# A change to a kernel

A Trainium2 kernel in Tile. Each change is traced through the code before it is run; then its result is given, and at the end why.

## The inputs

From the reference program:

~~~python
D_MODEL = 1024
BATCH = 1
SEQ = 256
DEPTH = 2
N_A = DEPTH // 2
N_B = DEPTH - N_A
H_A = 4
DK_A = D_MODEL // H_A
DV_A = 2 * DK_A
WIDTH_A = H_A * DV_A
CHUNK = 128
ROPE_BASE_A = 10000.0
H_B = 16
QK_NOPE = 128
QK_ROPE = 64
V_HEAD = 128
Q_LORA = 768
KV_LORA = 512
WIDTH_B = H_B * V_HEAD
Q_BLOCK = 128
ROPE_BASE_B = 10000.0
IN_A = H_A * DK_A * 2 + WIDTH_A + WIDTH_A
IN_B = Q_LORA + WIDTH_B
DEEPNORM_ALPHA = (2.0 * DEPTH) ** 0.25
DEEPNORM_BETA = (8.0 * DEPTH) ** -0.25
DEPTH_2 = 1
CHUNK_2 = 64
D_RNN = 1024
RNN_BLOCKS = 16
RNN_BLOCK_DIM = D_RNN // RNN_BLOCKS
CONV_WIDTH = 4
LRU_C = 8.0
N_HEADS = 16
N_KV_HEADS = 4
HEAD_DIM = 64
D_ATTN = N_HEADS * HEAD_DIM
D_KV = N_KV_HEADS * HEAD_DIM
IDX_HEADS = 8
IDX_DIM = 64
TOPK_MAX = 256
D_FF = 4 * D_MODEL
N_BRANCHES = 2
EPS = 1e-6
SPLITS = (D_RNN, D_RNN, D_ATTN, D_KV, D_KV, IDX_HEADS * IDX_DIM, IDX_DIM, IDX_HEADS, N_BRANCHES * D_MODEL)
_drawn_inputs = setup_inputs
def setup_inputs(seed=0):
    out = dict(first_inputs(seed))
    for name, value in second_inputs(seed + 1).items():
        if name != "x":
            out[name + "_2"] = value
    return out
def setup_inputs(seed=0):
    import zlib
    import numpy as np
    out = dict(_drawn_inputs(seed))
    spreads = {}
    factors = {'b_q_norm': 8.0,
     'kv_norm': 8.0,
     'norm1_w_2': 3.254,
     'rg_ba_2': 8.0,
     'rg_bx_2': 8.0,
     'q_norm_w_2': 8.0,
     'k_norm_w_2': 8.0,
     'idx_k_norm_w_2': 4.378,
     'gate_b_2': 8.0,
     'norm2_w_2': 3.208}
    for name, (base, spread) in spreads.items():
        noise = np.random.default_rng([zlib.crc32(name.encode()), seed]).standard_normal(out[name].shape)
        drawn = base * np.exp(spread * noise) if base else spread * noise
        out[name] = __import__('jax').numpy.asarray(drawn.astype(out[name].dtype))
    for name, factor in factors.items():
        out[name] = (out[name] * factor).astype(out[name].dtype)
    return out
~~~

## The kernel

This version passes the check below. Parts that the changes do not touch are left out, as marked.

~~~python
import numpy as np
import concourse.bass as bass
import concourse.tile as tile
from concourse import mybir
F32 = mybir.dt.float32
F32R = mybir.dt.float32r
BF16 = mybir.dt.bfloat16
AF = mybir.ActivationFunctionType
ALU = mybir.AluOpType
AX = mybir.AxisListType
P = 128
S = 256
D = 1024
ALPHA = 4.0 ** 0.25
NEG = -1.0e30
GONE = -3.0e38
RAW_BUFS = 4
W_BUFS = 8
AHEAD = 7
T2_BUFS = 13
LAG_A = 7
LAG_B = 6
LAG_C = 6
DEFER_S = 2
DEFER_O = 4
DEC_AT = 3
ON_DVE = {}
WARM = 8
OPENING = ((0, 1), (1, 1), (2, 2), (4, 2), (6, 2))
STEPS = ("w0 w1 b x0 x1 x2 x3 g0 z0 g1 x4 a z1 g2 x5 a z2 g3 x6 a z3 g4 x7 a z4 g5 a z5 g6 a z6 g7 a "
         "G00 z7 r a G01 a G10 G11 O00 O01 O10 O11").split()
A_ORDER = [("av", "ag", "aq", "ak")] + [("aq", "ak", "av", "ag")] * 3
def ar(a, b):
    return np.arange(a, b)
def head_pairs():
    return [(8 * (p // 4) + p % 4, 8 * (p // 4) + 4 + p % 4) for p in range(8)]
def plan():
    L = []
    def add(name, arr, k0, nk, cols):
        L.append((name, arr, k0, nk, np.asarray(cols)))
    for h in range(4):
        for nm in A_ORDER[h]:
# ... lines 43 to 46 left out
            else:
                o = h * 512 + (4096 if nm == "ag" else 2048)
                first = nm == "av" and h == 0
                for k0, nk in OPENING if first else ((0, 2), (2, 2), (4, 2), (6, 2)):
                    if first:
                        add("x", "xT", k0, nk, ar(0, 256))
                    add(nm, "a_in", k0, nk, ar(o, o + 512))
    for k in range(16):
        add("ao", "a_out", k, 1, ar(0, 1024))
# ... lines 56 to 61 left out
    for g in range(4):
        for pr in range(2):
            h0 = 4 * g + 2 * pr
            add("bqr", "uq", 0, 6, np.concatenate(
                [ar(hh * 192 + 128, hh * 192 + 192) for hh in (h0, h0 + 1)]))
        for pr in range(2):
            h0 = 4 * g + 2 * pr
            for hh in (h0, h0 + 1):
                add("bqn", "uq", 0, 6, ar(hh * 192, hh * 192 + 128))
# ... lines 71 to 90 left out
    for c in range(2):
        cols = np.concatenate([ar(oq + h * 64, oq + h * 64 + 64) for pr in prs[4 * c:4 * c + 4] for h in pr])
        for j in range(4):
            add("cq", "c_in", 2 * j, 2, cols)
# ... lines 95 to 109 left out
    def ff_in(g):
        if g == 0:
            for j in range(4):
                add("fi", "ff_in", 2 * j, 2, ar(0, 512))
        else:
            for m in ff_group(g):
                add("fi", "ff_in", 0, 8, ar(m * 128, m * 128 + 128))
# ... lines 117 to 123 left out
NFG = 15
def ff_group(g):
    return range(4) if g == 0 else range(2 * g + 2, 2 * g + 4)
ROWS = [("lng0", 1024), ("lnb0", 1024), ("qn", 768), ("kvn", 512), ("lng1", 1024), ("lnb1", 1024),
        ("norm1", 1024), ("idxn", 64), ("qkn", 128), ("gb00", 512), ("gb10", 512), ("gb01", 512),
        ("gb11", 512), ("norm2", 1024)]
NTA = 512 + 1024
NTB = 512 + 384
NTC = 384
ROW_IDX = sum(r[1] for r in ROWS[:7])
HALF = (slice(0, 64), slice(64, 128))
CT = ((0, slice(0, 128)), (1, slice(128, 384)))
class Piece:
    def __init__(self, h, l, nk, n):
        self.h = h[:, :nk * n].rearrange("p (k n) -> p k n", k=nk)
        self.l = l[:, :nk * n].rearrange("p (k n) -> p k n", k=nk)
        self.nk = nk
        self.n = n
def body(ctx, nc, tc, wpk, tabs, cols, rows, wab, xtok, out, start="A", stop="C"):
    PS = bass.MemoryType.PSUM
    big = ctx.enter_context(tc.tile_pool(name="big", bufs=1))
    t2p = ctx.enter_context(tc.tile_pool(name="t2p", bufs=T2_BUFS))
    rowp = ctx.enter_context(tc.tile_pool(name="rowp", bufs=6))
    smp = ctx.enter_context(tc.tile_pool(name="smp", bufs=12))
    rawp = ctx.enter_context(tc.tile_pool(name="rawp", bufs=RAW_BUFS))
    wp = ctx.enter_context(tc.tile_pool(name="wp", bufs=W_BUFS))
    accp = ctx.enter_context(tc.tile_pool(name="accp", bufs=4, space=PS))
    trp = ctx.enter_context(tc.tile_pool(name="trp", bufs=2, space=PS))
    attp = ctx.enter_context(tc.tile_pool(name="attp", bufs=2, space=PS))
    dma = nc.sync.dma_start
    V = nc.vector
    A = nc.scalar
    G = nc.gpsimd
    mm = nc.tensor.matmul
    def acc():
        return accp.tile([P, 512], F32, tag="acc", name="acc")
    def tr():
        return trp.tile([P, 512], F32, tag="tr", name="tr")
    def att():
        return attp.tile([P, 512], F32, tag="att", name="att")
    def t2():
        return t2p.tile([P, 512], F32, tag="t2", name="t2")
    def t2r():
        return t2p.tile([P, 512], F32R, tag="t2", name="t2r")
    def sm():
        return smp.tile([P, 16], F32, tag="sm", name="sm")
    def urgent(fn, *args):
        with tc.high_priority():
            fn(*args)
    def transpose(dst, src):
        nc.tensor.transpose(dst, src, ident)
    pieces = plan()
    first = 0
    if start != "A":
        mark = {"B": "bql", "C": "ci0"}[start]
        first = next(i for i, p in enumerate(pieces) if p[0] == mark)
    offs = np.concatenate([[0], np.cumsum([p[3] * len(p[4]) for p in pieces])]) * P
    ready = []
    state = {"fetch": first, "take": first}
    spare = {}
    for name in ("ao", "bo"):
        i0 = next(i for i, p in enumerate(pieces) if p[0] == name)
        spare[i0 + 9] = "s4"
        spare[i0 + 10] = "s5"
    def split(h, l, src, copy=None):
        (copy or A.copy)(h, src)
        V.tensor_sub(l, src, h.bitcast(F32))
    def fetch():
        i = state["fetch"]
        state["fetch"] += 1
        name, _, k0, nk, cs = pieces[i]
        w = nk * len(cs)
        if i < 2 * len(OPENING) and w <= 512:
            raw = t2()
        else:
            raw = rawp.tile([P, 1024], F32, tag="raw", name="raw")
        dma(raw[:, :w], wpk[int(offs[i]):int(offs[i + 1])].rearrange("(p c) -> p c", p=P))
        if name == "x":
            d = slice(k0 * 256, k0 * 256 + w)
            split(xTh[:, d], xTl[:, d], raw[:, :w])
            ready.append((name, None))
            return
        if i in spare:
            hl = big.tile([P, 2048], F32R, tag=spare[i], name="whl")
        else:
            hl = wp.tile([P, 2048], F32R, tag="whl", name="whl")
        split(hl[:, :w], hl[:, 1024:1024 + w], raw[:, :w], V.tensor_copy if i % 6 in ON_DVE.get(name, ()) else None)
        ready.append((name, Piece(hl[:, :1024], hl[:, 1024:], nk, len(cs))))
        state["last"] = hl[:, 1024:1025].bitcast(F32)
    later = []
    def defer(n, fn):
        later.append([n, fn])
    def settle():
        while later:
            later.pop(0)[1]()
    def take(name):
        for item in later:
            item[0] -= 1
        while later and later[0][0] <= 0:
            later.pop(0)[1]()
        while state["fetch"] < min(state["take"] + 1 + AHEAD, len(pieces)):
            fetch()
        state["take"] += 1
        got, pc = ready.pop(0)
        assert got == name, (got, name)
        return pc
    def mm3(ps, ah, al, bh, bl, st, sp):
        mm(ps, lhsT=ah, rhs=bh, start=st, stop=False)
        mm(ps, lhsT=ah, rhs=bl, start=False, stop=False)
        mm(ps, lhsT=al, rhs=bh, start=False, stop=sp)
    def ftile(ps, pc, off, act):
        ah, al = act
        for k in range(pc.nk):
            w = slice(off, off + 128)
            mm3(ps, pc.h[:, k, w], pc.l[:, k, w], ah[:, k], al[:, k], k == 0, k == pc.nk - 1)
    def tpart(ps, pc, act, t, k0, first, last):
        ah, al = act
        tk = slice(t * 128, t * 128 + 128)
        for k in range(pc.nk):
            mm3(ps, ah[:, k0 + k, tk], al[:, k0 + k, tk], pc.h[:, k], pc.l[:, k],
                first and k == 0, last and k == pc.nk - 1)
    def tgemm(name, npieces, act, before=None):
        ps = [None, None]
        k0 = 0
        for i in range(npieces):
            if before:
                before(i)
            pc = take(name)
            for t in range(2):
                if i == 0:
                    ps[t] = acc()
                tpart(ps[t][:, :pc.n], pc, act, t, k0, i == 0, i == npieces - 1)
            k0 += pc.nk
        return ps
    def tfirst(groups, act, done):
        held = [[take(name) for _ in range(n)] for name, n in groups]
        for t in range(2):
            for gi, pcs in enumerate(held):
                ps = acc()
                for i, pc in enumerate(pcs):
                    tpart(ps[:, :pc.n], pc, act, t, i * pc.nk, i == 0, i == len(pcs) - 1)
                done(gi, t, ps)
    def proj(name, nk, act, lag, done):
        ah, al = act
        pcs = {}
        ps = {}
        for i in range(nk + lag):
            if i < nk:
                pcs[i] = take(name)
            for t, k in ((0, i), (1, i - lag)):
                if not 0 <= k < nk:
                    continue
                if k == 0:
                    ps[t] = [acc(), acc()]
                tk = slice(t * 128, t * 128 + 128)
                pc = pcs[k]
                for n in range(2):
                    c = slice(n * 512, n * 512 + 512)
                    mm3(ps[t][n], ah[:, k, tk], al[:, k, tk], pc.h[:, 0, c], pc.l[:, 0, c],
                        k == 0, k == nk - 1)
                if k == nk - 1:
                    urgent(done, t, ps[t])
    def transposed(src, k0, n, dst, t, scale=None):
        for g in range(0, n, 4):
            c = min(4, n - g)
            ps = tr()
            for i in range(c):
                transpose(ps[:, i * 128:i * 128 + 128], src[:, (g + i) * 128:(g + i + 1) * 128])
            sl = (slice(None), slice(k0 + g, k0 + g + c), slice(t * 128, t * 128 + 128))
            v = ps[:, :c * 128].rearrange("p (k n) -> p k n", k=c)
            h, l = dst[0][sl], dst[1][sl]
            if scale is None:
                split(h, l, v)
            else:
                A.activation(out=h, in_=v, func=AF.Copy, scale=scale)
                V.scalar_tensor_tensor(l, v, scale, h.bitcast(F32), op0=ALU.mult, op1=ALU.subtract)
    def stacked(src, dst, n):
        v = dst.rearrange("p (j k n) -> p j k n", j=2, k=n)
        for j in range(2):
            own, other = HALF[j], HALF[1 - j]
            A.copy(v[own, j], src[own])
            V.tensor_sub(v[other, j], src[own], v[own, j].bitcast(F32))
    def parts(st, j, i):
        n = st.shape[1] // 2
        return st[:, j * n + i * 128:j * n + i * 128 + 128]
    def half_product(ps, st, j, bh, bl, first=True):
        mm(ps, lhsT=st, rhs=bh, start=first, stop=False)
        mm(ps, lhsT=st[HALF[j]], rhs=bl[HALF[j]], start=False, stop=True)
    def rsqrt(dst, src, n, mul, add):
        tmp = sm()
        V.tensor_scalar(tmp[:, :n], src, mul, add, op0=ALU.mult, op1=ALU.add)
        G.tensor_tensor(dst, tmp[:, :n], mhalf[:, :n], op=ALU.pow)
    def load(dst, src):
        if "last" in state:
            V.tensor_copy(dst[:, 0:1], state["last"])
        dma(dst, src)
    def row(name):
        i = [r[0] for r in ROWS].index(name)
        o = sum(r[1] for r in ROWS[:i])
        w = ROWS[i][1]
        got = []
        for c in range(0, w, 512):
            n = min(512, w - c)
            r = rowp.tile([P, 512], F32, tag="row", name="row")
            load(r[:, :n], rows[:, o + c:o + c + n])
            got.append(r[:, :n])
        return got
    def hilo(tag, kt, parts=2):
        t = big.tile([P, parts * kt * 256], F32R, tag=tag, name=tag)
        v = t.rearrange("p (a k n) -> p a k n", a=parts, k=kt)
        return [v[:, i] for i in range(parts)]
    def flat(tag, n):
        return big.tile([P, n], F32, tag=tag, name=tag)
    def wide(ap, m):
        return ap.unsqueeze(1).to_broadcast([P, m, ap.shape[1]])
    ident = flat("ident", 128)
    tiny = flat("tiny", 160)
    mhalf = tiny[:, 0:16]
    V.memset(mhalf, -0.5)
    wz = big.tile([P, 512], BF16, tag="rowk", name="wz")
    V.memset(wz, 0.0)
    warm = acc()
    for _ in range(WARM):
        mm(warm, lhsT=wz[:, 0:128], rhs=wz, start=True, stop=True)
    if start == "A":
        xt = big.tile([P, 4096], F32R, tag="s0", name="s0")
        xTh, xTl = xt[:, :2048], xt[:, 2048:]
        xT = [v.rearrange("p (k n) -> p k n", k=8) for v in (xTh, xTl)]
        tab = flat("tab", NTA)
        cosA = tab[:, 0:256]
        sinA = tab[:, 256:512]
        decA = tab[:, 512:1536].rearrange("p (h n) -> p h n", h=4)
        oT = hilo("s1", 16, 1) + hilo("s2", 16, 1)
        def ropeA(name):
            ps = acc().rearrange("p (m n) -> p m n", m=2)
            for m in range(2):
                ftile(ps[:, m], take(name), 0, xT)
            a = t2().rearrange("p (m n) -> p m n", m=2)
            b = t2().rearrange("p (m n) -> p m n", m=2)
            r = t2().rearrange("p (m n) -> p m n", m=2)
# ... lines 364 to 370 left out
        def decayed(h, q, k):
            st = att()
            for kk in range(2):
                mm(st[:, 0:256], lhsT=k[:, kk, 0:128], rhs=q[:, kk, :], start=kk == 0, stop=kk == 1)
            for kk in range(2):
                mm(st[:, 256:384], lhsT=k[:, kk, 128:256], rhs=q[:, kk, 128:256],
                   start=kk == 0, stop=kk == 1)
            pt = t2()
            V.tensor_mul(pt[:, 0:256], st[:, 0:256], decA[:, h])
            V.tensor_mul(pt[:, 256:384], st[:, 256:384], decA[:, h, 0:128])
            hd[h]["pt"] = [t2r(), t2r()]
            split(*(p[:, :384] for p in hd[h]["pt"]), pt[:, :384])
        def retained(h):
            (ph, pl), v, us = (hd[h][n] for n in ("pt", "v", "us"))
            for t in range(2):
                o = att()
                for i in range(t + 1):
                    c = slice((t + i) * 128, (t + i) * 128 + 128)
                    mm3(o, ph[:, c], pl[:, c], *v[i], i == 0, i == t)
                s = sm()
# ... lines 391 to 396 left out
        def tables(i):
            if i == 0:
                load(tab[:, :512], tabs[:, 128:640])
            if i == DEC_AT:
                load(tab[:, 512:], tabs[:, 640:128 + NTA])
                load(ident, tabs[:, 0:128])
        hd = {}
        for h in range(4):
            d = hd[h] = {}
            for part in A_ORDER[h]:
# ... lines 407 to 411 left out
                elif part == "av":
                    vps = tgemm("av", 4 if h else len(OPENING), xT, None if h else (lambda i: take("x")))
                    d["v"] = [[t2r(), t2r()] for _ in range(2)]
                    for t in range(2):
                        split(*d["v"][t], vps[t])
                else:
                    gps = tgemm("ag", 4, xT, tables if h == 0 else None)
# ... lines 419 to 424 left out
            defer(DEFER_O, lambda h=h: retained(h))
    xs = flat("xs", 2048).rearrange("p (t n) -> p t n", t=2)
    def normal(xin, t, ps):
        z = [t2(), t2()]
        s = sm()
        for n in range(2):
            V.scalar_tensor_tensor(z[n], xin[n], ALPHA, ps[n], op0=ALU.mult, op1=ALU.add, accum_out=s[:, n:n + 1])
        nm, rs = s[:, 4:5], s[:, 6:7]
        V.tensor_scalar(nm, s[:, 0:1], s[:, 1:2], -1.0 / 1024.0, op0=ALU.add, op1=ALU.mult)
        junk = t2()
        for n in range(2):
            A.activation(out=junk, in_=z[n], func=AF.Square, bias=nm, accum_out=s[:, 2 + n:3 + n])
        return z, nm, rs, s
    def inverse(rs, s):
        V.tensor_scalar(s[:, 5:6], s[:, 2:3], s[:, 3:4], 1024.0 * 1e-5, op0=ALU.add, op1=ALU.add)
        G.tensor_tensor(rs, s[:, 5:6], mhalf[:, 0:1], op=ALU.pow)
    def times(rowt, c):
        for r in rowt:
            G.tensor_scalar(r, r, c, None, op0=ALU.mult)
    def halves(x, t):
        return [x[:, t, 0:512], x[:, t, 512:1024]]
    def finish():
        for t in range(2):
            dma(out[t * 128:t * 128 + 128, :], xs[:, t])
# ... lines 449 to 453 left out
        def norm0(t, ps):
            z, nm, rs, s = normal(halves(xs, t), t, ps)
            zg = [t2(), t2()]
            for n in range(2):
                V.scalar_tensor_tensor(zg[n], z[n], nm, g[n], op0=ALU.add, op1=ALU.mult)
            inverse(rs, s)
            for n, x in enumerate(halves(xs, t)):
                V.scalar_tensor_tensor(x, zg[n], rs, b[n], op0=ALU.mult, op1=ALU.add)
                transposed(x, 4 * n, 4, x1T, t)
# ... lines 463 to 465 left out
    else:
        dma(ident, tabs[:, 0:128])
        dma(xs, xtok)
        if start == "B":
            x1T = hilo("s0", 8)
            for t in range(2):
                transposed(xs[:, t], 0, 8, x1T, t)
    pcol = flat("pcol", 80)
    load(pcol, cols)
    cw = pcol[:, 0:32].rearrange("p (m j) -> p m j", m=8)
# ... lines 476 to 482 left out
    A.activation(out=e, in_=lam, func=AF.Abs)
    A.activation(out=e, in_=e, func=AF.Exp, scale=-1.0)
    V.tensor_scalar(q, e, 2.0, None, op0=ALU.add)
# ... lines 486 to 494 left out
    V.scalar_tensor_tensor(spl, ser, 2.0, spl, op0=ALU.mult, op1=ALU.add)
    V.tensor_scalar(spl2, spl, -8.0, None, op0=ALU.mult)
    V.tensor_scalar(spln, spl, 4.0, None, op0=ALU.mult)
    V.tensor_scalar(spl, spl, -4.0, None, op0=ALU.mult)
    if start in "AB":
        tab = flat("tab", NTA)
        load(tab[:, :NTB], tabs[:, 128 + NTA:128 + NTA + NTB])
        cosB = tab[:, 0:256]
        sinB = tab[:, 256:512]
        maskB = tab[:, 512:896]
        qT = hilo("s4", 6)
        latT = hilo("s5", 4)
        def rmsn(ps, w, dst, t):
            s = sm()
            y = t2()
            A.activation(out=y, in_=ps, func=AF.Square, accum_out=s[:, 0:1])
            rsqrt(s[:, 2:3], s[:, 0:1], 1, 1.0 / 512.0, 1e-6)
            V.scalar_tensor_tensor(y, ps, s[:, 2:3], w, op0=ALU.mult, op1=ALU.mult)
            transposed(y, 0, 4, dst, t)
# ... lines 514 to 530 left out
                V.tensor_add(s[:, 0:1], s[:, 0:1], s[:, 1:2])
                rsqrt(sq[:, t:t + 1], s[:, 0:1], 1, 192.0 / 768.0, 192e-6)
        tfirst([("bql", 4), ("bql", 4)], x1T, ql_done)
        w2 = row("kvn")
        ps = tgemm("blat", 4, x1T)
        with tc.high_priority():
            for t in range(2):
                rmsn(ps[t], w2[0], latT, t)
        def ropeB(ps, m, dst):
            n = m * 256
            rot = t2()
            for i in range(4):
                a, b = 32 * i, 32 * (i ^ 1)
                A.copy(rot[a:a + 32, :n], ps[b:b + 32, :n])
            q = t2()
            V.tensor_mul(q[:, :n].rearrange("p (m n) -> p m n", m=m), ps[:, :n].rearrange("p (m n) -> p m n", m=m),
                         wide(cosB, m))
            r3 = rot[:, :n].rearrange("p (m n) -> p m n", m=m)
            V.tensor_mul(r3, r3, wide(sinB, m))
            V.tensor_add(dst, q[:, :n], rot[:, :n])
        kr = flat("rowk", 256)
        ps = acc()
        ftile(ps[:, :256], take("bkr"), 0, x1T)
        ropeB(ps, 1, kr)
        krs = big.tile([P, 512], F32R, tag="khl", name="krs")
        krh, krl = krs[:, 0:256], krs[:, 256:512]
        split(krh, krl, kr)
        oT = hilo("s1", 16, 1) + hilo("s2", 16, 1)
        def head(j, qn, qhl, qr, qs, pr, kn, khl, pl):
            c = slice(j * 128, j * 128 + 128)
            ck = slice(j * 256, j * 256 + 256)
            pj = HALF[j]
            sc = att()
            mm(sc[:, 0:128], lhsT=qn[:, c], rhs=kn[:, c], start=True, stop=False)
            mm(sc[:, 0:128], lhsT=qr[pj, pr * 256:pr * 256 + 128], rhs=kr[pj, 0:128], start=False, stop=True)
            mm3(sc[:, 128:384], qhl[:, 0, j], qhl[:, 1, j], khl[0][:, ck], khl[1][:, ck], True, False)
            half_product(sc[:, 128:384], parts(qs, j, pr), j, krh, krl, first=False)
            s = sm()
            pb = t2()
            for t, c in CT:
                V.tensor_tensor_reduce(out=pb[:, c], in0=sc[:, c], in1=maskB[:, c], scale=1.0,
                                       scalar=GONE, op0=ALU.add, op1=ALU.max, accum_out=s[:, t:t + 1])
            V.scalar_tensor_tensor(s[:, 2:4], s[:, 0:2], -1.0, sq, op0=ALU.mult, op1=ALU.mult)
            for t, c in CT:
                A.activation(out=pb[:, c], in_=pb[:, c], func=AF.Exp, scale=sq[:, t:t + 1],
                             bias=s[:, 2 + t:3 + t], accum_out=s[:, 4 + t:5 + t])
            V.reciprocal(s[:, 6:8], s[:, 4:6])
            for t, c in CT:
                V.tensor_scalar(pb[:, c], pb[:, c], s[:, 6 + t:7 + t], None, op0=ALU.mult)
            pp = tr()
            for i in range(3):
                transpose(pp[:, i * 128:i * 128 + 128], pb[:, i * 128:i * 128 + 128])
            pt = t2r()
            split(pt[:, 0:256], pt[:, 256:512], pp[:, 0:256])
            A.copy(pl, pp[:, 256:384])
            return pt, pl
        def mix(h, j, pt, vs, v, u):
            o = att()
            pt, pl = pt
            c = slice(j * 128, j * 128 + 128)
            mm3(o[:, 0:256], vs[:, c], vs[:, 256 + j * 128:384 + j * 128], pt[:, 0:256], pt[:, 256:512], True, False)
            mm(o[:, 128:256], lhsT=v[:, c], rhs=pl, start=False, stop=True)
            og = u[:, j * 256:j * 256 + 256]
            V.scalar_tensor_tensor(og, o[:, 0:256], 0.5, og, op0=ALU.mult, op1=ALU.mult)
            split(oT[0][:, h], oT[1][:, h], og)
        for g in range(4):
            ps = acc()
            for pr in range(2):
                ftile(ps[:, pr * 256:pr * 256 + 256], take("bqr"), 0, qT)
            qr = t2()
            ropeB(ps, 2, qr)
            qs = t2r()
            stacked(qr.rearrange("p (m n) -> p m n", m=2)[:, :, 128:256], qs, 2)
            for pr in range(2):
                ps = acc()
                for j in range(2):
                    ftile(ps[:, j * 256:j * 256 + 256], take("bqn"), 0, qT)
                pair = wp.tile([P, 2048], F32, tag="whl", name="pair")
                kn, qn, v, u = (pair[:, i * 512:i * 512 + 512] for i in range(4))
                pv = ps.rearrange("p (j n) -> p j n", j=2)
                A.copy(qn[:, 0:256].rearrange("p (j n) -> p j n", j=2), pv[:, :, 0:128])
                qhl = t2r().rearrange("p (a j n) -> p a j n", a=2, j=2)
                split(qhl[:, 0], qhl[:, 1], pv[:, :, 128:256])
                ps = acc()
                pc = take("bkn")
                for j in range(2):
                    ftile(ps[:, j * 256:j * 256 + 256], pc, j * 128, latT)
                pv = ps.rearrange("p (j n) -> p j n", j=2)
                A.copy(kn[:, 0:256].rearrange("p (j n) -> p j n", j=2), pv[:, :, 0:128])
                khl = [t2r(), t2r()]
                split(*khl, ps)
                ps = acc()
                pc = take("bv")
                for t in range(2):
                    tpart(ps[:, t * 256:t * 256 + 256], pc, latT, t, 0, True, True)
                vs = t2r()
                split(vs[:, 0:256], vs[:, 256:512], ps[:, 0:256])
                A.copy(v[:, 0:256], ps[:, 256:512])
                pts = [head(j, qn, qhl, qr, qs, pr, kn, khl, v[:, 256 + j * 128:384 + j * 128]) for j in range(2)]
                ps = acc()
                for j in range(2):
# ... lines 632 to 634 left out
                for j in range(2):
                    mix(4 * g + 2 * pr + j, j, pts[j], vs, v, u)
    def meansq(x, t, dst, power):
        s = sm()
        junk = t2()
        for n, h in enumerate(halves(x, t)):
            A.activation(out=junk, in_=h, func=AF.Square, accum_out=s[:, n:n + 1])
        V.tensor_scalar(s[:, 2:3], s[:, 0:1], s[:, 1:2], 1024.0 * 1e-6, op0=ALU.add, op1=ALU.add)
        if power == 1:
            G.tensor_tensor(dst, s[:, 2:3], mhalf[:, 0:1], op=ALU.pow)
        else:
            V.reciprocal(dst, s[:, 2:3])
    def normed(t, w):
        r2 = tiny[:, 18 + t:19 + t]
        meansq(xs, t, r2, 1)
        for n, x in enumerate(halves(xs, t)):
            h = t2()
            V.scalar_tensor_tensor(h, x, r2, w[n], op0=ALU.mult, op1=ALU.mult)
            transposed(h, 4 * n, 4, hT, t)
# ... lines 654 to 661 left out
        def norm1(t, ps):
            z, nm, rs, s = normal(halves(xs, t), t, ps)
            zg = [t2(), t2()]
            for n in range(2):
                V.scalar_tensor_tensor(zg[n], z[n], nm, g[n], op0=ALU.add, op1=ALU.mult)
            inverse(rs, s)
            for n, x in enumerate(halves(xs, t)):
                V.scalar_tensor_tensor(x, zg[n], rs, b[n], op0=ALU.mult, op1=ALU.add)
            if stop != "B":
                normed(t, w1)
        proj("bo", 16, oT, LAG_B, norm1)
        if stop == "B":
            return finish()
    else:
        w1 = row("norm1")
        times(w1, 32.0)
        hT = hilo("s0", 8)
        for t in range(2):
            normed(t, w1)
    tab = flat("tab", NTA)
    load(tab[:, :NTC], tabs[:, 128 + NTA + NTB:128 + NTA + NTB + NTC])
    sel = tab[:, 384:768]
    score = tab[:, 768:1152]
    qks = big.tile([P, 3072], F32R, tag="s4", name="qks")
    qs = [qks[:, 1024 * c:1024 * c + 1024] for c in range(2)]
    kh = [qks[:, 2048 + 512 * j:2560 + 512 * j].rearrange("p (k n) -> p k n", k=2) for j in range(2)]
    kl = big.tile([P, 512], F32R, tag="khl", name="kl").rearrange("p (k n) -> p k n", k=2)
    qkv = flat("s5", 2048)
    q0 = qkv[:, 0:1024].rearrange("p (k n) -> p k n", k=8)
    vC = qkv[:, 1024:1536].rearrange("p (t n) -> p t n", t=2)
    iq0 = qkv[:, 1536:2048].rearrange("p (k n) -> p k n", k=4)
    k0 = tab[:, 1152:1408].rearrange("p (k n) -> p k n", k=2)
    ik0 = tab[:, 1408:1536]
    ix = big.tile([P, 1536], F32R, tag="s1", name="ix")
    iqs, ikh, ikl = ix[:, 0:1024], ix[:, 1024:1280], ix[:, 1280:1536]
    iwt = tiny[:, 24:40]
    srow = flat("srow", 192)
    load(srow, rows[:, ROW_IDX:ROW_IDX + 192])
    widx, wqk = srow[:, 0:64], srow[:, 64:192]
    idx0 = {}
    def in_done(gi, t, ps):
        if gi == 0:
            idx0[t] = t2()
            iq = idx0[t]
            A.copy(iq[:, 0:256], ps[:, 0:256])
            V.tensor_scalar(iwt[:, t * 8:t * 8 + 8], ps[:, 320:328], 64.0 ** -0.5 * 8.0 ** -0.5, None, op0=ALU.mult)
            s = sm()
            ik = t2()
            A.activation(out=ik[:, 0:64], in_=ps[:, 256:320], func=AF.Square, accum_out=s[:, 0:1])
            rsqrt(s[:, 1:2], s[:, 0:1], 1, 1.0 / 64.0, 1e-6)
            for i in range(2):
                V.scalar_tensor_tensor(ik[:, i * 64:i * 64 + 64], ps[:, 256:320], s[:, 1:2], widx,
                                       op0=ALU.mult, op1=ALU.mult)
            p2 = tr()
            transpose(p2[:, 0:128], ik[:, 0:128])
            split(ikh[:, t * 128:t * 128 + 128], ikl[:, t * 128:t * 128 + 128], p2[:, 0:128])
            if t == 0:
                A.copy(ik0, p2[:, 0:128])
        elif gi == 1:
            iq = idx0[t]
            A.copy(iq[:, 256:512], ps[:, 0:256])
            p2 = tr()
            for i in range(4):
                transpose(p2[:, i * 128:i * 128 + 128], iq[:, i * 128:i * 128 + 128])
            p2 = p2.rearrange("p (k n) -> p k n", k=4)
            if t == 0:
                A.copy(iq0, p2)
            else:
                stacked(p2, iqs, 4)
        else:
            if t == 0:
                V.tensor_mul(wqk[:, 0:64], wqk[:, 0:64], wqk[:, 64:128])
            s = sm()
            kk = t2()
            for i in range(4):
                A.activation(out=kk[:, i * 64:i * 64 + 64], in_=ps[:, i * 64:i * 64 + 64], func=AF.Square,
                             accum_out=s[:, i:i + 1])
            rsqrt(s[:, 4:8], s[:, 0:4], 4, 1.0 / 64.0, 1e-6)
            for i in range(4):
                V.scalar_tensor_tensor(kk[:, i * 64:i * 64 + 64], ps[:, i * 64:i * 64 + 64], s[:, 4 + i:5 + i],
                                       wqk[:, 0:64], op0=ALU.mult, op1=ALU.mult)
            A.copy(vC[:, t], ps[:, 256:512])
            p2 = tr()
            for i in range(2):
                transpose(p2[:, i * 128:i * 128 + 128], kk[:, i * 128:i * 128 + 128])
            p2 = p2[:, 0:256].rearrange("p (k n) -> p k n", k=2)
            tk = slice(t * 128, t * 128 + 128)
            for j in range(2):
                own, other = HALF[j], HALF[1 - j]
                A.copy(kh[j][own, :, tk], p2[own])
                A.copy(kh[j][other, :, tk], p2[own])
                V.tensor_sub(kl[own, :, tk], p2[own], kh[j][own, :, tk].bitcast(F32))
            if t == 0:
                A.copy(k0, p2)
    tfirst([("ci0", 4), ("ci1", 2), ("ckv", 4)], hT, lambda gi, t, ps: urgent(in_done, gi, t, ps) if gi < 2 else in_done(gi, t, ps))
    prio = tc.high_priority()
    prio.__enter__()
    for g in range(4):
        rels = []
        for j in range(2):
            sc = att()
            mm(sc[:, 0:128], lhsT=iq0[HALF[j], g], rhs=ik0[HALF[j]], start=True, stop=True)
            half_product(sc[:, 128:384], parts(iqs, j, g), j, ikh, ikl)
            rel = t2()
            A.activation(out=rel[:, :384], in_=sc[:, :384], func=AF.Relu)
            rels.append(rel)
        for j in range(2):
            i = 2 * g + j
            for t, c in CT:
                prev = tab[:, c] if i == 0 else score[:, c]
                w = iwt[:, t * 8 + i:t * 8 + i + 1]
                V.scalar_tensor_tensor(score[:, c], rels[j][:, c], w, prev, op0=ALU.mult, op1=ALU.add)
    prio.__exit__(None, None, None)
    for t, c in CT:
        s = sm()
        for r in range(8):
            V.max(out=s[:, 0:8], in_=score[:, c])
            V.match_replace(out=score[:, c], in_to_replace=s[:, 0:8], in_values=score[:, c], imm_value=GONE)
        V.tensor_scalar(sel[:, c], score[:, c], -2.0e38, NEG, op0=ALU.is_gt, op1=ALU.mult)
    rq = tiny[:, 40:72].rearrange("p (t h) -> p t h", t=2)
    for c in range(2):
        ps = tgemm("cq", 4, hT)
        for t in range(2):
            q = t2()
            A.copy(q, ps[t])
            q2 = tr()
            A.activation(out=q2, in_=ps[t], func=AF.Square)
            s = sm()
            V.tensor_reduce(s[:, 0:8], q2.rearrange("p (h d) -> p h d", h=8), axis=AX.X, op=ALU.add)
            rsqrt(rq[:, t, c * 8:c * 8 + 8], s[:, 0:8], 8, 1.0, 64e-6)
            p2 = tr()
            for i in range(4):
                transpose(p2[:, i * 128:i * 128 + 128], q[:, i * 128:i * 128 + 128])
            p2 = p2.rearrange("p (k n) -> p k n", k=4)
            if t == 0:
                A.copy(q0[:, 4 * c:4 * c + 4], p2)
            else:
                stacked(p2, qs[c], 4)
    yr = []
    ya = hilo("s2", 8)
    def scores(p):
        blk = p // 4
        s = sm()
        mx = s[:, 0:4].rearrange("p (t j) -> p t j", t=2)
        nb = s[:, 4:8].rearrange("p (t j) -> p t j", t=2)
        pbs = [t2(), t2()]
        scs = [att(), att()]
        for j in range(2):
            mm(scs[j][:, 0:128], lhsT=q0[HALF[j], p], rhs=k0[HALF[j], blk], start=True, stop=True)
            half_product(scs[j][:, 128:384], parts(qs[blk], j, p % 4), j, kh[j][:, blk], kl[:, blk])
        for j in range(2):
            for t, c in CT:
                V.tensor_tensor_reduce(out=pbs[j][:, c], in0=scs[j][:, c], in1=sel[:, c], scale=1.0, scalar=GONE,
                                       op0=ALU.add, op1=ALU.max, accum_out=mx[:, t, j:j + 1])
        V.scalar_tensor_tensor(nb, mx, -1.0, rq[:, :, 2 * p:2 * p + 2], op0=ALU.mult, op1=ALU.mult)
        for j in range(2):
            for t, c in CT:
                A.activation(out=pbs[j][:, c], in_=pbs[j][:, c], func=AF.Exp, scale=rq[:, t, 2 * p + j:2 * p + j + 1],
                             bias=nb[:, t, j:j + 1], accum_out=s[:, 8 + 2 * j + t:9 + 2 * j + t])
        V.reciprocal(s[:, 12:16], s[:, 8:12])
        for j in range(2):
            for t, c in CT:
                V.tensor_scalar(pbs[j][:, c], pbs[j][:, c], s[:, 12 + 2 * j + t:13 + 2 * j + t], None, op0=ALU.mult)
        return pbs
    def values(p, pbs):
        g = 2 * (p // 4)
        pts = []
        for j in range(2):
            pp = tr()
            for i in range(3):
                transpose(pp[:, i * 128:i * 128 + 128], pbs[j][:, i * 128:i * 128 + 128])
            pt = t2()
            A.copy(pt[:, :384], pp[:, :384])
            pts.append(pt)
        o = att()
        for j in range(2):
            mm(o[64 * j:64 * j + 64, 0:256], lhsT=vC[:, 0, 64 * (g + j):64 * (g + j) + 64], rhs=pts[j][:, 0:256],
               start=True, stop=False)
        for j in range(2):
            mm(o[64 * j:64 * j + 64, 128:256], lhsT=vC[:, 1, 64 * (g + j):64 * (g + j) + 64],
               rhs=pts[j][:, 256:384], start=False, stop=True)
        split(ya[0][:, p], ya[1][:, p], o[:, 0:256])
    rnn = {}
    wbs = {}
    def rnn_weights(q):
        wbs[q] = []
        for i in range(2):
            wb = rowp.tile([P, 512], F32, tag="row", name="wb")
            load(wb, wab[:, q * 1024 + i * 512:q * 1024 + i * 512 + 512])
            wbs[q].append(wb)
    def rnn_space():
        two = flat("s1", 4096)
        one = [wp.tile([P, 2048], F32, tag="whl", name="buf") for _ in range(2)]
        for b in one:
            V.memset(b[:, 0:1], 0.0)
        for name, v in (("av", two[:, :2048]), ("gx", two[:, 2048:]), ("mv", one[0]), ("gl", one[1])):
            rnn[name] = v
    def tile8(name, m):
        return rnn[name][:, m * 256:m * 256 + 256]
    def conv(m):
        px = acc()[:, 0:256]
        ftile(px, take("crx"), 0, hT)
        xc = t2()[:, 0:256]
        A.activation(out=xc, in_=px, func=AF.Identity, scale=cw[:, m, 3:4], bias=cb[:, m:m + 1])
        for j in (2, 1, 0):
            d = 3 - j
            V.scalar_tensor_tensor(xc[:, d:], px[:, :256 - d], cw[:, m, j:j + 1], xc[:, d:],
                                   op0=ALU.mult, op1=ALU.add)
        return xc
    def gates(m, xc):
        wb = wbs[m // 4]
        zz = acc()
        for i in range(2):
            o = (m % 2) * 256 + i * 128
            mm(zz[:, i * 256:i * 256 + 256], lhsT=wb[(m % 4) // 2][:, o:o + 128], rhs=xc, start=True, stop=True)
        tt = t2()
        A.activation(out=tt[:, 0:256], in_=zz[:, 0:256], func=AF.Tanh, scale=0.5, bias=hba[:, m:m + 1])
        A.activation(out=tt[:, 256:512], in_=zz[:, 256:512], func=AF.Tanh, scale=0.5, bias=hbx[:, m:m + 1])
# ... lines 880 to 882 left out
        A.activation(out=tile8("av", m), in_=la, func=AF.Exp, scale=c, bias=c)
        A.activation(out=tile8("mv", m), in_=la, func=AF.Exp, scale=c2, bias=c2)
        A.activation(out=la, in_=la, func=AF.Tanh, scale=nc_, bias=nc_)
        V.scalar_tensor_tensor(tile8("mv", m), tile8("mv", m), 1.0, la, op0=ALU.add, op1=ALU.mult)
    def gelu(m):
        pg = acc()[:, 0:256]
        ftile(pg, take("crg"), 0, hT)
        w = t2()[:, 0:256]
        A.activation(out=w, in_=pg, func=AF.Square, scale=0.044715 ** 0.5)
        V.scalar_tensor_tensor(w, w, 1.0, pg, op0=ALU.add, op1=ALU.mult)
        A.activation(out=w, in_=w, func=AF.Tanh, scale=0.7978845608028654)
        V.scalar_tensor_tensor(tile8("gl", m), w, 1.0, pg, op0=ALU.add, op1=ALU.mult)
    def recur():
        yr.extend(hilo("s1", 8))
        A.activation(out=rnn["mv"], in_=rnn["mv"], func=AF.Sqrt)
        for q in range(2):
            c = slice(q * 1024, q * 1024 + 1024)
            mv, gx, gl = (rnn[name][:, c] for name in ("mv", "gx", "gl"))
            V.scalar_tensor_tensor(mv, mv, 0.5, gx, op0=ALU.mult, op1=ALU.mult)
# ... lines 902 to 905 left out
        for q in range(2):
            split(yr[0][:, 4 * q:4 * q + 4], yr[1][:, 4 * q:4 * q + 4],
                  rnn["mv"][:, q * 1024:q * 1024 + 1024].rearrange("p (m n) -> p m n", m=4))
    pend = {}
    def attend():
        p = pend["p"]
        with tc.high_priority():
            nxt = scores(p + 1) if p < 7 else None
            if p >= 0:
                values(p, pend["pbs"])
        pend.update(p=p + 1, pbs=nxt)
# ... lines 917 to 920 left out
    def gate_gemm(br, n):
        gb = row(f"gb{br}{n}")[0]
        gps = tgemm(f"cg{br}", 4, hT)
        for t in range(2):
            w = gts[br, n, t] = t2()
            V.tensor_add(w, gps[t], gb)
            A.activation(out=w, in_=w, func=AF.Tanh, scale=0.5)
    def gated(br, n, t, ps):
        w = gts[br, n, t]
        V.scalar_tensor_tensor(w, w, 1.0, ps, op0=ALU.add, op1=ALU.mult)
        if br == 0:
            return
        if not mT:
            for tag in ("s4", "s5"):
                mt = big.tile([P, 2048], F32R, tag=tag, name="mt")
                mT.append(mt.rearrange("p (k n) -> p k n", k=8))
        V.tensor_add(w, w, gts[0, n, t])
        transposed(w, 4 * n, 4, mT, t, scale=0.5)
    def out_gemm(br, n):
        name, y = (("cor", yr), ("coa", ya))[br]
        if (br, n) == (1, 1):
            tfirst([(name, 4)], y, lambda gi, t, ps: urgent(gated, br, n, t, ps))
        else:
            ops = tgemm(name, 4, y)
            for t in range(2):
                gated(br, n, t, ops[t])
# ... lines 947 to 967 left out
    times(w2, 32.0)
    h2T = hilo("s1", 8)
    def after_merge(t, ps):
        for n, x in enumerate(halves(xs, t)):
            V.tensor_add(x, ps[n], x)
            h = t2()
            V.tensor_mul(h, x, w2[n])
            transposed(h, 4 * n, 4, h2T, t)
    proj("cwo", 8, mT, LAG_C, after_merge)
    hid = {}
    def hidden(g):
        n = len(ff_group(g))
        hh = big.tile([P, n * 512], F32R, tag="s2" if g == 0 else ("s4", "s5")[g % 2], name="hh")
        hid[g] = hh.rearrange("p (a m n) -> p a m n", a=2, m=n)
        return hid[g]
    def relu2(ps):
        r = t2()
        A.activation(out=r, in_=ps, func=AF.Relu)
        V.tensor_mul(r, r, r)
        return r
    def ff_first(gi, t, ps):
        transposed(relu2(ps), 0, 4, [hid[0][:, 0], hid[0][:, 1]], t)
    def ff_in(g):
        if g == 0:
            hidden(0)
            tfirst([("fi", 4)], h2T, ff_first)
            return
        ps = att()
        for m in range(2):
            ftile(ps[:, m * 256:m * 256 + 256], take("fi"), 0, h2T)
        hh = hidden(g)
        split(hh[:, 0], hh[:, 1], relu2(ps).rearrange("p (m n) -> p m n", m=2))
    def ff_out(g):
        hh = hid.pop(g)
        ms = range(len(ff_group(g)))
        pcs = [take("fo") for _ in ms]
        for t in range(2):
            tk = slice(t * 128, t * 128 + 128)
            for n in range(2):
                c = slice(n * 512, n * 512 + 512)
                for m in ms:
                    mm3(fps[t][n], hh[:, 0, m, tk], hh[:, 1, m, tk], pcs[m].h[:, 0, c], pcs[m].l[:, 0, c],
                        g == 0 and m == 0, g == NFG - 1 and m == ms[-1])
    ff_in(0)
# ... lines 1012 to 1018 left out
    for t in range(2):
        for n in range(2):
            c = slice(n * 512, n * 512 + 512)
            o = t2()
            V.scalar_tensor_tensor(o, fps[t][n], r3[:, t:t + 1], xs[:, t, c], op0=ALU.mult, op1=ALU.add)
# ... lines 1024 to 1027 left out
    def angles(half):
        inv = (f(10000.0) ** (-np.arange(half, dtype=f) / f(half))).astype(f)
        ang = (np.arange(S, dtype=f)[:, None] * inv[None, :]).astype(f)
        return np.cos(ang).T.astype(f), np.sin(ang).T.astype(f)
# ... lines 1032 to 1050 left out
def pack(inp):
# ... lines 1052 to 1054 left out
    prs = head_pairs()
    order = np.concatenate([ar(h * 64, h * 64 + 64) for pr in prs for h in pr])
    arrs = {
        "xT": x.T, "a_in": g["a_w_in"][0], "a_out": g["a_w_out"][0], "b_in": g["b_w_in"][0],
# ... lines 1059 to 1061 left out
    }
    parts = []
    for name, a, k0, nk, cs in plan():
        w = arrs[a][k0 * 128:(k0 + nk) * 128][:, cs]
        parts.append(np.ascontiguousarray(w.reshape(nk, 128, len(cs)).transpose(1, 0, 2)).reshape(-1))
    wpk = np.concatenate(parts)
    rowv = {"lng0": g["ln_g"][0], "lnb0": g["ln_b"][0], "lng1": g["ln_g"][1], "lnb1": g["ln_b"][1],
            "qn": g["b_q_norm"][0], "kvn": g["kv_norm"], "norm1": g["norm1_w_2"][0], "norm2": g["norm2_w_2"][0],
# ... lines 1070 to 1075 left out
    def col(v):
        return v.reshape(8, 128).T
# ... lines 1078 to 1089 left out
def build(nc, aps, out, start="A", stop="C"):
    from contextlib import ExitStack
    with tile.TileContext(nc, schedule_with_timeline_sim=True) as tc:
        with ExitStack() as ctx:
            body(ctx, nc, tc, aps["wpk"], aps["tabs"], aps["cols"], aps["rows"], aps["wab"], aps["xtok"], out,
                 start, stop)
def kernel(**inputs):
    import concourse.bacc as bacc
    from concourse.bass_utils import run_bass_kernel_spmd
    arrays = pack(inputs)
    nc = bacc.Bacc("TRN2", target_bir_lowering=False, num_devices=1)
    aps = {n: nc.dram_tensor(n, a.shape, F32, kind="ExternalInput").ap() for n, a in arrays.items()}
    out = nc.dram_tensor("out", (S, D), F32, kind="ExternalOutput").ap()
    build(nc, aps, out)
    r = run_bass_kernel_spmd(nc, [arrays], core_ids=[0])
    return np.asarray(r.results[0]["out"]).reshape(1, S, D)
~~~

## The check

Each version is built for the chip and then run in the instruction-level simulator with its race detector on. The run must end, and the outputs must be finite and agree with the reference within bounds. A version can fail by a data race, a semaphore race, a deadlock, NaN or inf, wrong values, a read of memory that it has not written, or a refusal by the build. The simulator fills memory that was never written with NaN and refuses most reads of bytes that still belong to an earlier tile. Tile gives a tile its slot at its first write; tiles of one tag take their slots in the order in which the code first writes them, while other ready work may be reordered; a deadlock over slots is found when the kernel is built.

## Change 1, to the kernel above

~~~diff
--- before.py
+++ after.py
@@ -306,9 +306,9 @@
     def parts(st, j, i):
         n = st.shape[1] // 2
         return st[:, j * n + i * 128:j * n + i * 128 + 128]
-    def half_product(ps, st, j, bh, bl, first=True):
+    def half_product(ps, st, bh, bl, first=True):
         mm(ps, lhsT=st, rhs=bh, start=first, stop=False)
-        mm(ps, lhsT=st[HALF[j]], rhs=bl[HALF[j]], start=False, stop=True)
+        mm(ps, lhsT=st, rhs=bl, start=False, stop=True)
     def rsqrt(dst, src, n, mul, add):
         tmp = sm()
         V.tensor_scalar(tmp[:, :n], src, mul, add, op0=ALU.mult, op1=ALU.add)
@@ -340,7 +340,7 @@
     tiny = flat("tiny", 160)
     mhalf = tiny[:, 0:16]
     V.memset(mhalf, -0.5)
-    wz = big.tile([P, 512], BF16, tag="rowk", name="wz")
+    wz = big.tile([P, 512], BF16, tag="khl", name="wz")
     V.memset(wz, 0.0)
     warm = acc()
     for _ in range(WARM):
@@ -548,23 +548,28 @@
             r3 = rot[:, :n].rearrange("p (m n) -> p m n", m=m)
             V.tensor_mul(r3, r3, wide(sinB, m))
             V.tensor_add(dst, q[:, :n], rot[:, :n])
-        kr = flat("rowk", 256)
+        kr, krz = tab[:, 896:1152], tab[:, 1152:1408].rearrange("p (j n) -> p j n", j=2)
+        V.memset(krz, 0.0)
+        krs = big.tile([P, 1024], F32R, tag="khl", name="krs")
+        krh = krs[:, 0:256]
+        krl = krs[:, 256:768].rearrange("p (j n) -> p j n", j=2)
+        V.memset(krl.bitcast(F32), 0.0)
         ps = acc()
         ftile(ps[:, :256], take("bkr"), 0, x1T)
         ropeB(ps, 1, kr)
-        krs = big.tile([P, 512], F32R, tag="khl", name="krs")
-        krh, krl = krs[:, 0:256], krs[:, 256:512]
-        split(krh, krl, kr)
+        A.copy(krh, kr)
+        for j in range(2):
+            V.tensor_sub(krl[HALF[j], j], kr[HALF[j]], krh[HALF[j]].bitcast(F32))
+            V.tensor_copy(krz[HALF[j], j], kr[HALF[j], 0:128])
         oT = hilo("s1", 16, 1) + hilo("s2", 16, 1)
         def head(j, qn, qhl, qr, qs, pr, kn, khl, pl):
             c = slice(j * 128, j * 128 + 128)
             ck = slice(j * 256, j * 256 + 256)
-            pj = HALF[j]
             sc = att()
             mm(sc[:, 0:128], lhsT=qn[:, c], rhs=kn[:, c], start=True, stop=False)
-            mm(sc[:, 0:128], lhsT=qr[pj, pr * 256:pr * 256 + 128], rhs=kr[pj, 0:128], start=False, stop=True)
+            mm(sc[:, 0:128], lhsT=qr[:, pr * 256:pr * 256 + 128], rhs=krz[:, j], start=False, stop=True)
             mm3(sc[:, 128:384], qhl[:, 0, j], qhl[:, 1, j], khl[0][:, ck], khl[1][:, ck], True, False)
-            half_product(sc[:, 128:384], parts(qs, j, pr), j, krh, krl, first=False)
+            half_product(sc[:, 128:384], parts(qs, j, pr), krh, krl[:, j], first=False)
             s = sm()
             pb = t2()
             for t, c in CT:
@@ -681,21 +686,28 @@
     tab = flat("tab", NTA)
     load(tab[:, :NTC], tabs[:, 128 + NTA + NTB:128 + NTA + NTB + NTC])
     sel = tab[:, 384:768]
-    score = tab[:, 768:1152]
+    kz = tab[:, 768:1280].rearrange("p (j k n) -> p j k n", j=2, k=2)
+    srow = tab[:, 1280:1472]
     qks = big.tile([P, 3072], F32R, tag="s4", name="qks")
     qs = [qks[:, 1024 * c:1024 * c + 1024] for c in range(2)]
     kh = [qks[:, 2048 + 512 * j:2560 + 512 * j].rearrange("p (k n) -> p k n", k=2) for j in range(2)]
-    kl = big.tile([P, 512], F32R, tag="khl", name="kl").rearrange("p (k n) -> p k n", k=2)
+    kl = big.tile([P, 1024], F32R, tag="khl", name="kl").rearrange("p (j k n) -> p j k n", j=2, k=2)
+    V.memset(kl.bitcast(F32), 0.0)
     qkv = flat("s5", 2048)
     q0 = qkv[:, 0:1024].rearrange("p (k n) -> p k n", k=8)
-    vC = qkv[:, 1024:1536].rearrange("p (t n) -> p t n", t=2)
-    iq0 = qkv[:, 1536:2048].rearrange("p (k n) -> p k n", k=4)
-    k0 = tab[:, 1152:1408].rearrange("p (k n) -> p k n", k=2)
-    ik0 = tab[:, 1408:1536]
-    ix = big.tile([P, 1536], F32R, tag="s1", name="ix")
-    iqs, ikh, ikl = ix[:, 0:1024], ix[:, 1024:1280], ix[:, 1280:1536]
+    vC = qkv[:, 1024:2048].rearrange("p (t g j n) -> p t g j n", t=2, g=2, j=2)
+    V.memset(qkv[:, 1024:2048], 0.0)
+    V.memset(kz, 0.0)
+    ix = big.tile([P, 2048], F32R, tag="s1", name="ix")
+    iqs, ikh = ix[:, 0:1024], ix[:, 1024:1280]
+    ikl = ix[:, 1280:1792].rearrange("p (j n) -> p j n", j=2)
+    V.memset(ikl.bitcast(F32), 0.0)
+    ix0 = flat("s2", 1152)
+    score = ix0[:, 768:1152]
+    iq0 = ix0[:, 0:512].rearrange("p (k n) -> p k n", k=4)
+    ik0 = ix0[:, 512:768].rearrange("p (j n) -> p j n", j=2)
+    V.memset(ik0, 0.0)
     iwt = tiny[:, 24:40]
-    srow = flat("srow", 192)
     load(srow, rows[:, ROW_IDX:ROW_IDX + 192])
     widx, wqk = srow[:, 0:64], srow[:, 64:192]
     idx0 = {}
@@ -714,9 +726,13 @@
                                        op0=ALU.mult, op1=ALU.mult)
             p2 = tr()
             transpose(p2[:, 0:128], ik[:, 0:128])
-            split(ikh[:, t * 128:t * 128 + 128], ikl[:, t * 128:t * 128 + 128], p2[:, 0:128])
-            if t == 0:
-                A.copy(ik0, p2[:, 0:128])
+            tk = slice(t * 128, t * 128 + 128)
+            A.copy(ikh[:, tk], p2[:, 0:128])
+            for j in range(2):
+                own = HALF[j]
+                V.tensor_sub(ikl[own, j, tk], p2[own, 0:128], ikh[own, tk].bitcast(F32))
+                if t == 0:
+                    A.copy(ik0[own, j], p2[own, 0:128])
         elif gi == 1:
             iq = idx0[t]
             A.copy(iq[:, 256:512], ps[:, 0:256])
@@ -740,7 +756,9 @@
             for i in range(4):
                 V.scalar_tensor_tensor(kk[:, i * 64:i * 64 + 64], ps[:, i * 64:i * 64 + 64], s[:, 4 + i:5 + i],
                                        wqk[:, 0:64], op0=ALU.mult, op1=ALU.mult)
-            A.copy(vC[:, t], ps[:, 256:512])
+            for j in range(2):
+                A.copy(vC[:, t, :, j, j * 64:j * 64 + 64],
+                       ps[:, 256:512].rearrange("p (g j n) -> p g j n", g=2, j=2)[:, :, j])
             p2 = tr()
             for i in range(2):
                 transpose(p2[:, i * 128:i * 128 + 128], kk[:, i * 128:i * 128 + 128])
@@ -750,9 +768,9 @@
                 own, other = HALF[j], HALF[1 - j]
                 A.copy(kh[j][own, :, tk], p2[own])
                 A.copy(kh[j][other, :, tk], p2[own])
-                V.tensor_sub(kl[own, :, tk], p2[own], kh[j][own, :, tk].bitcast(F32))
-            if t == 0:
-                A.copy(k0, p2)
+                V.tensor_sub(kl[own, j, :, tk], p2[own], kh[j][own, :, tk].bitcast(F32))
+                if t == 0:
+                    A.copy(kz[own, j], p2[own])
     tfirst([("ci0", 4), ("ci1", 2), ("ckv", 4)], hT, lambda gi, t, ps: urgent(in_done, gi, t, ps) if gi < 2 else in_done(gi, t, ps))
     prio = tc.high_priority()
     prio.__enter__()
@@ -760,8 +778,8 @@
         rels = []
         for j in range(2):
             sc = att()
-            mm(sc[:, 0:128], lhsT=iq0[HALF[j], g], rhs=ik0[HALF[j]], start=True, stop=True)
-            half_product(sc[:, 128:384], parts(iqs, j, g), j, ikh, ikl)
+            mm(sc[:, 0:128], lhsT=iq0[:, g], rhs=ik0[:, j], start=True, stop=True)
+            half_product(sc[:, 128:384], parts(iqs, j, g), ikh, ikl[:, j])
             rel = t2()
             A.activation(out=rel[:, :384], in_=sc[:, :384], func=AF.Relu)
             rels.append(rel)
@@ -807,8 +825,8 @@
         pbs = [t2(), t2()]
         scs = [att(), att()]
         for j in range(2):
-            mm(scs[j][:, 0:128], lhsT=q0[HALF[j], p], rhs=k0[HALF[j], blk], start=True, stop=True)
-            half_product(scs[j][:, 128:384], parts(qs[blk], j, p % 4), j, kh[j][:, blk], kl[:, blk])
+            mm(scs[j][:, 0:128], lhsT=q0[:, p], rhs=kz[:, j, blk], start=True, stop=True)
+            half_product(scs[j][:, 128:384], parts(qs[blk], j, p % 4), kh[j][:, blk], kl[:, j, blk])
         for j in range(2):
             for t, c in CT:
                 V.tensor_tensor_reduce(out=pbs[j][:, c], in0=scs[j][:, c], in1=sel[:, c], scale=1.0, scalar=GONE,
@@ -824,7 +842,7 @@
                 V.tensor_scalar(pbs[j][:, c], pbs[j][:, c], s[:, 12 + 2 * j + t:13 + 2 * j + t], None, op0=ALU.mult)
         return pbs
     def values(p, pbs):
-        g = 2 * (p // 4)
+        g = p // 4
         pts = []
         for j in range(2):
             pp = tr()
@@ -835,11 +853,9 @@
             pts.append(pt)
         o = att()
         for j in range(2):
-            mm(o[64 * j:64 * j + 64, 0:256], lhsT=vC[:, 0, 64 * (g + j):64 * (g + j) + 64], rhs=pts[j][:, 0:256],
-               start=True, stop=False)
+            mm(o[:, 0:256], lhsT=vC[:, 0, g, j], rhs=pts[j][:, 0:256], start=j == 0, stop=False)
         for j in range(2):
-            mm(o[64 * j:64 * j + 64, 128:256], lhsT=vC[:, 1, 64 * (g + j):64 * (g + j) + 64],
-               rhs=pts[j][:, 256:384], start=False, stop=True)
+            mm(o[:, 128:256], lhsT=vC[:, 1, g, j], rhs=pts[j][:, 256:384], start=False, stop=j == 1)
         split(ya[0][:, p], ya[1][:, p], o[:, 0:256])
     rnn = {}
     wbs = {}
~~~

### Trace

1. The diff in order.
- `half_product` loses `j`; its second product uses all 128 rows of `st` and `bl`.
- `wz` moves from tag "rowk" to "khl".
- B setup: `kr` and the new `krz` lie in `tab` 896:1408. `krs` grows to 1024 columns, with `krl` as two zero-padded 256-column planes.
- `head` uses `qr` and `krz` over full rows.
- C setup: `kz` and `srow` lie in `tab`, `kl` doubles, and `vC` becomes 1024 zero-padded columns. `ix` is 2048 wide, and a new `ix0` on tag "s2" holds `iq0`, `ik0` and `score`.
- `in_done` writes the halves per j. The index scores, `scores` and `values` read the padded operands.

2. Algebra of `half_product`. `stacked` puts the high part of head j in `v[own, j]` and the low part in `v[other, j]`. The first product is unchanged. The second was `st[HALF[j]]` by `bl[HALF[j]]`. It now multiplies all rows, so the low part in the other half meets `bl[other]`. Is that half zero? `V.memset(krl.bitcast(F32), 0.0)` clears both planes, and the subtraction then writes only `krl[HALF[j], j]`. Low times zero adds nothing while `st` is finite, and `stacked` writes every cell of `st`. The value is the same.

3. B buffers. `tab` has NTA = 1536 columns and B loads NTB = 896, so `maskB` ends at 896. `kr` takes 896:1152 and `krz` 1152:1408, which is 2 x 128. Nothing overlaps. `ropeB` writes all 256 columns of `kr` before `A.copy(krh, kr)` and the copies into `krz`. For j = 1, `krz[64:128, 1]` gets `kr[64:128, 0:128]`, and rows 0:64 stay zero from the memset. `qr` is fully written by `V.tensor_add(dst, ...)`, so no NaN meets a zero. `krs` needs 256 + 512 = 768 of 1024 columns; 768:1024 is never read. The dependencies of the overlapping memset and copy are tracked by Tile within each tile.

4. Tag "khl": `wz` (1024 bytes), `krs`, `kl`, with one slot sized to the largest, 4096 bytes. Could the memset of `krs` wait for ever on `wz`? The readers of `wz` are the eight warm matmuls, which need only the `wz` memset and `acc()`. `kl` waits for the last `head`, written earlier in the code. No cycle.

5. C `tab`: the table takes 0:384, `sel` 384:768, `kz` 768:1280 (j 2, k 2, n 128), and `srow` 1280:1472. These are disjoint and end below 1536. `load(srow, ...)` copies one column, then DMAs 192 columns over it; both touch only `srow`. `wqk` is still updated at t == 0 in place. No collision with `score`, which has left.

6. Tag "s2": `oT[1]`, then `ix0`, then `ya`, then `hid[0]`. `ix0` is first written by `V.memset(ik0, 0.0)`, after `proj("bo", ...)`, which holds the last reads of `oT`. `ya` is first written in `values` by `split(ya[0][:, p], ...)`. Does the last `ix0` read depend on that? The last reader is the `sel` computation on `score`, emitted before any `attend`. It needs `iq0`, `ik0` and the "s1" data, not `ya`. The wait is one-way, so no deadlock. Within `ix0`: `iq0` 0:512, `ik0` 512:768, `score` 768:1152. For i = 0 `prev` is `tab`, so `score` is written before it is read over both CT slices.

7. Tag "s1": `ix` is 2048 wide, with `iqs` 0:1024, `ikh` 1024:1280 and `ikl` 1280:1792 as 2 x 256. Its first write now comes sooner, a memset that waits on `oT[0]`; same direction. `ikl[own, j, tk]` is 64 x 128 against `p2[own, 0:128]`. At t = 0 and t = 1 the two `tk` slices fill all 256 columns of the own half. `ik0[own, j]` is filled at t == 0 only, and its 128 columns suffice. `iq0` is copied at gi == 1, t == 0. The DVE subtract has one PSUM input, as the Trainium skill allows.

8. Key path. `p2` is [128, 2, 128], so `p2[own]` fits `kz[own, j]` and `kl[own, j, :, tk]`. In `scores`, `kz[:, j, blk]` is 128 x 128 and `kl[:, j, blk]` is 128 x 256. For p = 0, blk = 0; for p = 7, blk = 1. `q0[:, p]` holds both heads, and the zero half of `kz` drops the other one. `kh[j]` is filled in both halves as before.

9. Value path. `vC` is 2 x 2 x 2 x 128 = 1024 columns at 1024:2048 of `qkv`. The copy target `vC[:, t, :, j, j*64:j*64+64]` is [128, 2, 64], and the source view `[:, :, j]` is the same. The old head was 2*(p//4) + j; the new (g, j) with g = p//4 reads 64*(2g + j) of the source. The indices agree.

10. PSUM in `values`. The j = 0 matmul, `start=True`, writes 256 columns on 128 rows, with rows 64:128 zero. The j = 1 matmul, `start=False`, adds its rows 64:128. Then 128:256 receives two more adds. The Trainium skill's PSUM page says a matmul without the first flag adds where the bit is set, and the j = 0 matmul set it for every quadrant and column. There is one group in one bank, so no second start clears it. Columns 0:128 never see `stop=True`; the skill says the last flag has no observable effect on the hardware.

11. Legality of the zero writes. Is an F32 memset into bytes later read as F32R a fault? Zero has the same bits in either form, and the own half is afterwards written as F32R. The Trainium skill states no rule on this, so a builder check on it remains a risk. Partition starts 0 and 64 match across operands.

12. Space in bytes per partition. "big" before, in printed tags: 512 + 640 + 16384 x 3 + 6144 + 8192 + 320 + 12288 + 8192 + 1024 + 2048 + 768 = 89280. The other pools: t2p 26624, rowp 12288, smp 768, rawp 16384, wp 65536. Total 210880. After: khl +2048, rowk -1024, srow -768, giving 211136, against 208 KiB = 212992. This fits by 1856 bytes on the printed tags; unseen lines might add tags.

13. Left-out lines (recur, gates, ql_done and others) could use an old name; nothing printed does. All three printed callers of `half_product` pass the new arguments.

14. Weighing. No printed line yields stale reads, changed values or a cycle. The riskiest new access is `ya` taking over the "s2" slot from `score`, closed by `sel` being computed before any `values`. The F32 zeroing of F32R tiles and the narrow space margin are the residual doubts. The forecast is a pass.

Verdict before the run: it passes the check (chance of passing: 83 in 100).

### Result

The version passed the check. It also gave the right result on a Trainium2 chip.

## Why change 1 passed

A near version was refused by the build:

~~~text
ValueError: Not enough space for pool "wp" with 64 kb per partition, max_allocated=0 in MemoryType.SB. There was 62.90625 kb per partition left
  Pool allocated at kernel.py:149
  line 1120, in kernel: build(nc, aps, out)
  line 1110, in build: with ExitStack() as ctx:
~~~

From that version to this one:

~~~diff
--- before.py
+++ after.py
@@ -341,5 +341,5 @@
     mhalf = tiny[:, 0:16]
     V.memset(mhalf, -0.5)
-    wz = big.tile([P, 512], BF16, tag="rowk", name="wz")
+    wz = big.tile([P, 512], BF16, tag="khl", name="wz")
     V.memset(wz, 0.0)
     warm = acc()
@@ -549,6 +549,5 @@
             V.tensor_mul(r3, r3, wide(sinB, m))
             V.tensor_add(dst, q[:, :n], rot[:, :n])
-        kr = flat("rowk", 512)
-        kr, krz = kr[:, 0:256], kr[:, 256:512].rearrange("p (j n) -> p j n", j=2)
+        kr, krz = tab[:, 896:1152], tab[:, 1152:1408].rearrange("p (j n) -> p j n", j=2)
         V.memset(krz, 0.0)
         krs = big.tile([P, 1024], F32R, tag="khl", name="krs")
@@ -688,5 +687,6 @@
     load(tab[:, :NTC], tabs[:, 128 + NTA + NTB:128 + NTA + NTB + NTC])
     sel = tab[:, 384:768]
-    score = tab[:, 768:1152]
+    kz = tab[:, 768:1280].rearrange("p (j k n) -> p j k n", j=2, k=2)
+    srow = tab[:, 1280:1472]
     qks = big.tile([P, 3072], F32R, tag="s4", name="qks")
     qs = [qks[:, 1024 * c:1024 * c + 1024] for c in range(2)]
@@ -697,5 +697,4 @@
     q0 = qkv[:, 0:1024].rearrange("p (k n) -> p k n", k=8)
     vC = qkv[:, 1024:2048].rearrange("p (t g j n) -> p t g j n", t=2, g=2, j=2)
-    kz = flat("rowk", 512).rearrange("p (j k n) -> p j k n", j=2, k=2)
     V.memset(qkv[:, 1024:2048], 0.0)
     V.memset(kz, 0.0)
@@ -704,10 +703,10 @@
     ikl = ix[:, 1280:1792].rearrange("p (j n) -> p j n", j=2)
     V.memset(ikl.bitcast(F32), 0.0)
-    ix0 = flat("s2", 768)
+    ix0 = flat("s2", 1152)
+    score = ix0[:, 768:1152]
     iq0 = ix0[:, 0:512].rearrange("p (k n) -> p k n", k=4)
     ik0 = ix0[:, 512:768].rearrange("p (j n) -> p j n", j=2)
     V.memset(ik0, 0.0)
     iwt = tiny[:, 24:40]
-    srow = flat("srow", 192)
     load(srow, rows[:, ROW_IDX:ROW_IDX + 192])
     widx, wqk = srow[:, 0:64], srow[:, 64:192]
~~~

The change was most likely to break on SBUF space. It doubles `krs` and `kl` on tag "khl" from 512 to 1024 columns, 2048 to 4096 bytes, and needs room for `krz`, `kz` and `ik0`. The near version widened "rowk" to 512 fp32 columns (2048 bytes, from 1024) and kept "srow" at 192 (768 bytes). The build then had 62.90625 KiB left for "wp", which needs 64 KiB: 1120 bytes short.

This version removes both tags, 2816 bytes, which leaves 1696 bytes spare. `kr` and `krz` go to `tab[:, 896:1152]` and `tab[:, 1152:1408]`, beyond the 896 loaded columns. `kz` and `srow` go to 768:1280 and 1280:1472. `score` leaves for `ix0[:, 768:1152]`, on a "s2" slot already 16384 bytes wide, and `wz` moves to "khl". The rule is in the message: the pools must fit the partition.

The values hold because each plane is cleared first, as by `V.memset(krl.bitcast(F32), 0.0)`, and only the own half is then filled. The full-row products therefore add zero for the other half.

The trace in hindsight. The forecast was right. Step 12 decides it. Its "1856 bytes" is a sum of printed tags against 212992; the message implies 1696 spare, 160 less, and does not say where the 160 go. The near version on the trace's sum would exceed by 960, against 1120 in the message, so the same 160 appears. Steps 2, 3, 5 and 8 give the right reasons for the values, and step 6 for the "s2" order. The result settles step 11's doubt over F32 memsets on F32R tiles: the build accepted them and the chip result was right. Step 13 rested partly on left-out lines.

To carry over. When zero-padded operands enlarge single-buffer tiles in a nearly full SBUF, add up every tag in bytes, and check that columns borrowed from another tile are neither loaded nor still read.
